# A change to a kernel

A Trainium2 kernel in Tile for eight cores. Each change is traced through the code before it is run; then its result is given, and at the end why.

## The inputs

From the reference program:

~~~python
D_MODEL = 1024
BATCH = 1
SEQ = 256
DEPTH = 1
CHUNK = 64
Q_BLOCK = 128
EPS = 1e-6
ROPE_THETA = 10000.0
DIFF_HEADS = 4
DIFF_HEAD_DIM = 64
DIFF_V_DIM = 2 * DIFF_HEAD_DIM
DIFF_WIDTH = DIFF_HEADS * 2 * DIFF_HEAD_DIM
CONV_WIDTH = 512
CONV_K = 3
N_MEM = 256
MEM_HEADS = 4
MEM_HEAD_DIM = 128
MEM_WIDTH = MEM_HEADS * MEM_HEAD_DIM
N_BRANCH = 3
BRANCH_WIDTH = 512
IN_SIZES = (DIFF_WIDTH, DIFF_WIDTH, DIFF_WIDTH,
            CONV_WIDTH, CONV_WIDTH, CONV_WIDTH,
            MEM_WIDTH, N_BRANCH * D_MODEL)
IN_TOTAL = sum(IN_SIZES)
N_EXPERTS = 32
TOP_K = 4
D_FF = D_MODEL
SWIGLU_LIMIT = 7.0
SWIGLU_ALPHA = 1.702
MOE_BLOCK = 256
kernel_name = "hybrid_diffattn_shortconv_memxattn_moe"
_drawn_inputs = setup_float32
def setup_float32(seed: int = 0) -> dict:
    key = jax.random.key(0)
    ks = jax.random.split(key, 26)
    f32 = jnp.float32
    L, D, E = DEPTH, D_MODEL, N_EXPERTS
    def nrm(k, shape, scale):
        return jax.random.normal(k, shape, f32) * scale
    def gain(k, shape):
        return 1.0 + 0.02 * jax.random.normal(k, shape, f32)
    return {
        "x": nrm(ks[0], (BATCH, SEQ, D), 1.0),
        "mem": nrm(ks[1], (BATCH, N_MEM, D), 1.0),
        "g_mix": gain(ks[2], (L, D)),
        "w_in": nrm(ks[3], (L, D, IN_TOTAL), D ** -0.5),
        "g_q_diff": gain(ks[4], (L, DIFF_HEAD_DIM)),
        "g_k_diff": gain(ks[5], (L, DIFF_HEAD_DIM)),
        "lambda_q1": nrm(ks[6], (L, DIFF_HEAD_DIM), 0.1),
        "lambda_k1": nrm(ks[7], (L, DIFF_HEAD_DIM), 0.1),
        "lambda_q2": nrm(ks[8], (L, DIFF_HEAD_DIM), 0.1),
        "lambda_k2": nrm(ks[9], (L, DIFF_HEAD_DIM), 0.1),
        "g_subln": gain(ks[10], (L, DIFF_V_DIM)),
        "conv_w": nrm(ks[11], (L, CONV_K, CONV_WIDTH), CONV_K ** -0.5),
        "g_mem": gain(ks[12], (L, D)),
        "w_mem_kv": nrm(ks[13], (L, D, 2 * MEM_WIDTH), D ** -0.5),
        "g_q_mem": gain(ks[14], (L, MEM_HEAD_DIM)),
        "g_k_mem": gain(ks[15], (L, MEM_HEAD_DIM)),
        "w_branch": nrm(ks[16], (L, N_BRANCH, BRANCH_WIDTH, D), BRANCH_WIDTH ** -0.5),
        "w_out": nrm(ks[17], (L, D, D), D ** -0.5),
        "g_ffn": gain(ks[18], (L, D)),
        "w_router": nrm(ks[19], (L, D, E), D ** -0.5),
        "b_router": nrm(ks[20], (L, E), 0.01),
        "w_gate_up": nrm(ks[21], (L, E, D, 2 * D_FF), D ** -0.5),
        "b_gate_up": nrm(ks[22], (L, E, 2 * D_FF), 0.02),
        "w_down": nrm(ks[23], (L, E, D_FF, D), D_FF ** -0.5),
        "b_down": nrm(ks[24], (L, E, D), 0.02),
    }
def setup_float32(seed=0):
    import zlib
    import numpy as np
    out = dict(_drawn_inputs(seed))
    spreads = {}
    factors = {'g_q_diff': 17.004,
     'g_k_diff': 11.87,
     'lambda_k2': 30.594,
     'g_mem': 5.829,
     'g_q_mem': 6.568,
     'g_k_mem': 8.0,
     'b_gate_up': 5.922,
     'b_down': 28.596,
     'lambda_q1': 64.0,
     'lambda_k1': 4.483,
     'g_subln': 8.0,
     'g_ffn': 3.321,
     'b_router': 7.161}
    for name, (base, spread) in spreads.items():
        noise = np.random.default_rng([zlib.crc32(name.encode()), seed]).standard_normal(out[name].shape)
        drawn = base * np.exp(spread * noise) if base else spread * noise
        out[name] = __import__('jax').numpy.asarray(drawn.astype(out[name].dtype))
    for name, factor in factors.items():
        out[name] = (out[name] * factor).astype(out[name].dtype)
    return out
def setup_inputs():
    return {k: jnp.asarray(v).astype(jnp.bfloat16) for k, v in setup_float32(0).items()}
~~~

## The kernel

This version passes the check below. Parts that the changes do not touch are left out, as marked.

~~~python
import numpy as np
import concourse.bass as bass
import concourse.tile as tile
from contextlib import ExitStack
from concourse import mybir
BF = mybir.dt.bfloat16
HF = mybir.dt.float16
F32 = mybir.dt.float32
U16 = mybir.dt.uint16
I32 = mybir.dt.int32
ACTF = mybir.ActivationFunctionType
OP = mybir.AluOpType
AX = mybir.AxisListType
ET = mybir.EngineType
ALL8 = ("core_a", "core_b", "hbm")
GROUPS = [list(range(8))]
EPS = 1e-6
CAP = 64
NBUF = 25
def input_shard_spec():
    return {
        "w_branch": (None, None, None, ALL8),
        "w_out": (None, ALL8, None),
        "w_gate_up": (None, ALL8, None, None),
        "b_gate_up": (None, ALL8, None),
        "w_down": (None, ALL8, None, None),
        "b_down": (None, ALL8, None),
    }
def _consts():
# ... lines 30 to 43 left out
    iota = np.tile(np.tile(np.arange(64), 2)[None, :], (128, 1))
# ... lines 45 to 58 left out
def kernel(tc, ins, outs):
    nc = tc.nc
    with tc.manual_schedule(engines={ET.SP}):
        _body(tc, nc, ins, outs[0])
def _body(tc, nc, ins, out):
# ... lines 64 to 74 left out
    V, G, S = nc.vector, nc.gpsimd, nc.scalar
    mmul = nc.tensor.matmul
    sync = nc.sync
    def T(pool, shape, dt, name):
        return pool.tile(shape, dt, name=name)
    def bc(ap, n):
        return ap.partition_broadcast(n)
    with ExitStack() as es:
# ... lines 83 to 110 left out
        S.dma_start(out=x_sb[0][:], in_=x[0:128, :])
# ... lines 112 to 126 left out
        def late_loads(arm):
            G.dma_start(out=cF[:], in_=cf_d[:])
            if arm == 1:
                for i, n in enumerate(["lambda_q1", "lambda_k1", "lambda_q2", "lambda_k2"]):
                    G.dma_start(out=lamv[:, i, :], in_=bc(ins[n][0], 128))
                G.dma_start(out=gsub[:], in_=bc(ins["g_subln"][0], 128))
            if arm == 0:
                G.dma_start(out=rowQ[0:1, :], in_=ins["g_q_mem"][:, :])
                G.dma_start(out=rowQ[1:2, :], in_=ins["g_k_mem"][:, :])
        def later_loads():
            G.dma_start(out=br[:], in_=bc(ins["b_router"][0], 64))
            G.dma_start(out=rowB[:], in_=ins["g_ffn"][0].rearrange("(k p) -> k p", p=128))
            G.dma_start(out=wr[:], in_=ins["w_router"][0].rearrange("(k p) e -> p k e", p=128))
            for m in range(2):
                G.dma_start(out=xown[m * 32:m * 32 + 16, :], in_=x[bass.ds(pid * 16 + m * 128, 16), :])
            G.dma_start(out=sel[:].rearrange("p m t -> p (m t)"), in_=sel_d[bass.ds(pid * 128, 128), :])
            G.dma_start(out=bgu[:], in_=ins["b_gate_up"][0])
            for h in range(2):
                G.dma_start(out=bd[64 * h:64 * h + 4, :], in_=ins["b_down"][0])
        with_cols = lambda t, c0, w: t[:, bass.ds(c0, w)].rearrange("(k p) n -> p k n", p=128)
        sync.dma_start(out=wo[:], in_=ins["w_out"][0])
        sync.dma_start(out=wg[:, :, 0, :], in_=with_cols(w_in, pid * 128 + 3584, 128))
        for arm in tc.Switch({ET.SP: role}, 3):
            if arm == 1:
                for s in (1, 0, 2):
                    sync.dma_start(out=seg[s][:, :, 0:128], in_=with_cols(w_in, (pid & 3) * 128 + 512 * s, 128))
            elif arm == 0:
                for m in range(2):
                    sync.dma_start(out=mem_sb[m][:], in_=mem[m * 128:(m + 1) * 128, :])
                sync.dma_start(out=seg[0][:], in_=with_cols(w_in, (pid & 1) * 256 + 3072, 256))
                sync.dma_start(out=seg[1][:], in_=with_cols(w_kv, (pid & 1) * 256, 256))
                sync.dma_start(out=seg[2][:], in_=with_cols(w_kv, (pid & 1) * 256 + 512, 256))
            else:
                for s in (2, 1, 0):
                    sync.dma_start(out=seg[s][:], in_=with_cols(w_in, (pid & 1) * 256 + 1536 + 512 * s, 256))
        for n in range(1, 3):
            sync.dma_start(out=wg[:, :, n, :], in_=with_cols(w_in, pid * 128 + (3584 + 1024 * n), 128))
        sync.dma_start(out=wb[:], in_=ins["w_branch"][0].rearrange("n (c p) d -> p n c d", p=128))
        order = [(e, c) for e in range(2) for c in range(12)]
        order += [(2, c) for c in range(8)] + [(3, c) for c in range(8)]
        order += [(2, c) for c in range(8, 12)] + [(3, c) for c in range(8, 12)]
        stream = []
        slots = {}
        wsrc = [wpool]
        limit = [33]
        def load_next(after=None):
            if len(slots) >= limit[0]:
                return
            e, c = order[len(slots)]
            t = wsrc[0].tile([128, 2048], BF, name="wc")
            if c < 8:
                dst, src = t[:], ins["w_gate_up"][0, e, c * 128:(c + 1) * 128, :]
            elif e < 3:
                k = 2 * (c - 8)
                dst = t[:].rearrange("p (k d) -> p k d", k=2)
                src = ins["w_down"][0, e, k * 128:(k + 2) * 128, :].rearrange("(k p) d -> p k d", p=128)
            else:
                q = c - 8
                dst = t[:].rearrange("p (k d) -> p k d", k=8)
                src = ins["w_down"][0, e, :, q * 256:(q + 1) * 256].rearrange("(k p) d -> p k d", p=128)
            d = sync.dma_start(out=dst, in_=src)
            if len(stream) >= 3:
                tc.add_manual_dep(d.ins, stream[-3].ins.name,
                                  mybir.DependencyInfo(mybir.DependencyClass.Sync, mybir.DependencyReason.DATA),
                                  reason="bounded prefetch")
            if after is not None:
                tc.add_manual_dep(d.ins, after.ins.name,
                                  mybir.DependencyInfo(mybir.DependencyClass.Sync, mybir.DependencyReason.DATA),
                                  reason="the exchange goes first")
            stream.append(d)
            slots[e, c] = dst
        def load_to(n, after=None):
            while len(slots) < n:
                load_next(after)
        def mark(i):
            fl = G.memset(flag[:, i:i + 1], 0.0)
            tc.keep_in_program_order(fl)
            return fl
        load_to(9)
        idB = cB[:, 0:128]
        upB = cB[:, 128:256]
        foldB = cB[:, 256:384].rearrange("p (m c) -> p m c", m=2)
        e64 = cB[0:64, 384:448]
        oneh = cB[0:4, 448:704]
        identF = cF[:, 0:128]
        iotaF = cF[:, 128:256]
        idH = T(sb, [128, 128], HF, "idH")
        oneB = T(sb, [128, 128], BF, "oneB")
        halfs = T(sb, [128, 8], F32, "halfs")
        V.memset(halfs[:], -0.5)
        V.memset(oneB[:], 1.0)
        def rsqrt(dst, src, n, tmp):
            V.tensor_scalar(tmp, src, 1.0 / n, EPS, OP.mult, OP.add)
            G.tensor_tensor(dst, tmp, halfs[0:dst.shape[0], 0:dst.shape[-1]], OP.pow)
        wrF = T(sb, [128, 8, 32], F32, "wrF")
        brF = T(sb, [64, 32], F32, "brF")
        colA = T(sb, [128, 8], F32, "colA")
        colB = T(sb, [128, 8], F32, "colB")
        hT = T(p1, [128, 8, 256], HF, "hT")
        th = T(p1, [128, 3, 256], HF, "th")
        ysend = T(p1, [128, 512], BF, "ysend")
        Y = T(p1, [128, 8, 512], BF, "Y")
        part = T(p1, [128, 2, 1024], BF, "part")
        V.memset(ysend[:], 0.0)
        def col_of(row, n, dst, ps):
            rT = ps.tile([128, 128], BF, name="rT")
            nc.tensor.transpose(rT[:, 0:n], row[0:n, :], idB[0:n, 0:n])
            V.tensor_copy(dst, rT[:, 0:dst.shape[-1]])
        def norm_squares(pool, src, ss, m, tag):
            jA = T(pool, [128, 512], BF, "jA%d" % m + tag)
            jV = T(pool, [128, 512], BF, "jV%d" % m + tag)
            S.activation(jA[:], src[m][:, 0:512], ACTF.Square, accum_out=ss[:, m, 0:1])
            V.scalar_tensor_tensor(jV[:], src[m][:, 512:1024], 1.0, src[m][:, 512:1024], OP.mult, OP.mult, accum_out=ss[:, m, 1:2])
        def norm_scale(pool, ss, tag):
            s1 = T(pool, [128, 2], F32, "s1" + tag)
            r = T(pool, [128, 2], F32, "r" + tag)
            V.tensor_tensor(s1[:], ss[:, :, 0], ss[:, :, 1], OP.add)
            rsqrt(r[:], s1[:], 1024, s1[:])
            return r
        def norm_diag(pool, r, tag):
            dg = T(pool, [128, 2, 2, 128], BF, "dg" + tag)
            for m in range(2):
                V.tensor_scalar(dg[:, m, 0, :], idB, r[:, m:m + 1], None, OP.mult)
                V.scalar_tensor_tensor(dg[:, m, 1, :], idB, r[:, m:m + 1], dg[:, m, 0, :], OP.mult, OP.subtract)
            return dg
        def norm_transpose(src, dg, gcol, dst, ps, ks=range(8), wu=None, wn=256):
            for k in ks:
                xt = ps.tile([128, 256], F32, name="xt")
                if wu is not None:
                    mmul(wu[:, 0:wn], lhsT=junk[:, 0:128], rhs=junk[:, 0:wn], start=True, stop=True)
                for m in range(2):
                    for h in range(2):
                        mmul(xt[:, m * 128:(m + 1) * 128], lhsT=src[m][:, k * 128:(k + 1) * 128], rhs=dg[:, m, h, :], start=h == 0, stop=h == 1)
                if k % 2 == 0:
                    S.mul(dst[:, k, :], xt[:], gcol[:, k:k + 1])
                else:
                    V.tensor_scalar(dst[:, k, :], xt[:], gcol[:, k:k + 1], None, OP.mult)
        def keep_warm(ps, n, name="wu"):
            wu = ps.tile([128, 512], F32, name=name)
            for _ in range(n):
                mmul(wu[:], lhsT=junk[:, 0:128], rhs=junk[:], start=True, stop=True)
        def gates(ps, names=("gp0", "gp1")):
            for n in range(3):
                gp = ps.tile([128, 256], F32, name=names[n % 2])
                for k in range(8):
                    mmul(gp[:], lhsT=wg[:, k, n, :], rhs=hT[:, k, :], start=k == 0, stop=k == 7)
                S.activation(th[:, n, :], gp[:], ACTF.Tanh, scale=0.5)
# ... lines 274 to 278 left out
        for arm in tc.Switch(dis, 3):
            with tc.sbuf_pool(name="ar%d" % arm, bufs=1) as ar:
                with tc.psum_pool(name="psa%d" % arm, bufs=1) as ps, tc.psum_pool(name="psx%d" % arm, bufs=4) as psx:
# ... lines 282 to 289 left out
                    wu = ps.tile([128, 512], F32, name="wu")
                    for _ in range(2 if arm == 1 else 6):
                        mmul(wu[:], lhsT=junk[:, 0:128], rhs=junk[:], start=True, stop=True)
                    col_of(rowA[:], 8, colA[:], ps)
# ... lines 294 to 297 left out
                    if arm == 0:
                        norm_squares(ar, mem_sb, ssm, 1, "m")
                        rm = norm_scale(ar, ssm, "m")
                    norm_transpose(x_sb, dgx, colA, hT, psx, range(0, 4), wu, 512 if arm == 0 else 256)
                    if arm == 0:
                        dgm = norm_diag(ar, rm, "m")
                    norm_transpose(x_sb, dgx, colA, hT, psx, range(4, 8), wu, 512 if arm == 0 else 256)
                    if arm != 1:
                        colR = T(ar, [128, 12], F32, "colR")
                        col_of((rowM if arm == 0 else rowC)[:], 16, colR[:], ps)
                memT_of = None
                if arm == 0:
# ... lines 310 to 313 left out
                elif arm == 0:
                    _memattn(tc, nc, ar, hT, memT, memT_of, seg, colR, identF, idB, idH, ysend, rsqrt, part, rowQ, idB, later_loads, gates)
                else:
                    _conv(tc, nc, ar, hT, seg, colR, pid, ysend)
                if arm == 2:
# ... lines 319 to 321 left out
        with tc.collective(replica_groups=GROUPS, shared_outs=[Y[:]], sems=1) as cc:
# ... lines 323 to 325 left out
            cc.wait_inc(s, inc, acquire=[Y[:]])
        load_to(14, sent)
        P2 = T(sb, [128, 2048], BF, "P2")
        mT = T(p1, [128, 256], BF, "mT")
        with tc.psum_pool(name="ps1", bufs=1) as ps:
# ... lines 331 to 333 left out
            cB_ps = ps.tile([128, 8], BF, name="cBp")
            nc.tensor.transpose(cB_ps[:], rowB[:], idB[0:8, 0:8])
            V.tensor_copy(colB[:], cB_ps[:])
            pr = []
            chunks = [[Y[:, h, 0:256] for h in (4, 5, 2, 3)],
                      [Y[:, 6 + h // 2, (h % 2) * 256:(h % 2) * 256 + 256] for h in range(4)],
                      [Y[:, h // 2, (h % 2) * 256:(h % 2) * 256 + 256] for h in range(4)]]
            for n in range(3):
                bo = ps.tile([128, 256], F32, name="bo%d" % n)
# ... lines 343 to 350 left out
        with tc.psum_pool(name="ps1b", bufs=1) as ps:
            for m in range(2):
                for hf in range(2):
                    wp = ps.tile([128, 512], F32, name="wp%d%d" % (m, hf))
                    mmul(wp[:], lhsT=mT[:, m * 128:(m + 1) * 128], rhs=wo[:, hf * 512:(hf + 1) * 512], start=True, stop=True)
                    dst = part[:, m, hf * 512:(hf + 1) * 512]
                    if hf == 0:
                        S.mul(dst, wp[:], 0.5)
                    else:
                        V.tensor_scalar(dst, wp[:], 0.5, None, OP.mult)
            keep_warm(ps, 16)
        with tc.collective(replica_groups=GROUPS, shared_outs=[P2[:]], sems=1) as cc:
# ... lines 363 to 366 left out
            cc.wait_inc(s, inc, acquire=[P2[:]])
        load_to(22, sent)
        p1s.close()
        p2 = es.enter_context(tc.sbuf_pool(name="p2", bufs=1))
# ... lines 371 to 373 left out
        HU = T(sb, [128, 2, 1024], U16, "HU")
        GU = T(sb, [128, 2, 64], U16, "GU")
        H = HU[:].bitcast(HF)
        x2s = T(p2, [128, 1024], BF, "x2s")
        psA = es.enter_context(tc.psum_pool(name="psA", bufs=1))
        acc = [[psA.tile([128, 512], F32, name="acc%d%d" % (m, hf)) for hf in range(2)] for m in range(2)]
        with tc.psum_pool(name="ps2", bufs=1) as ps, tc.sbuf_pool(name="own", bufs=1) as ow:
            xt = ps.tile([128, 8, 64], F32, name="x2T")
            xq = [ps.tile([64, 512], F32, name="xq%d" % hf) for hf in range(2)]
            lg = ps.tile([64, 32], F32, name="lg")
# ... lines 384 to 395 left out
            with tc.manual_schedule(engines={ET.PE, ET.Activation, ET.DVE}):
# ... lines 397 to 412 left out
                for k in range(0, 8, 4):
                    V.tensor_tensor(xg[:, k:k + 4, :], xt[:, k:k + 4, :], colB[:, k:k + 4].unsqueeze(2).broadcast_to([128, 4, 64]), OP.mult)
                for k in range(8):
                    mmul(lg[:], lhsT=xg[:, k, :], rhs=wrF[:, k, :], start=k == 0, stop=k == 7)
                for hf in range(2):
                    S.mul(send[:, hf * 512:(hf + 1) * 512], xq[hf][:], r[:])
                V.scalar_tensor_tensor(lgs[:], lg[:], r[:], brF[:], OP.mult, OP.add)
                V.max(top[:], lgs[:])
# ... lines 421 to 436 left out
        with tc.collective(replica_groups=GROUPS, shared_outs=[HU[:], GU[:]], sems=2) as cc:
# ... lines 438 to 443 left out
            for i, dst in enumerate((HU, GU)):
                cc.wait_inc(cc.sems[i], inc[i], acquire=[dst[:]])
        load_to(NBUF, sent)
        wpool2 = es.enter_context(tc.sbuf_pool(name="wp2", bufs=6))
        wsrc[0] = wpool2
        load_to(NBUF + 6, sent)
        wsrc[0] = wpool
        xgA = T(p2, [128, 8, CAP], HF, "xgA")
        xgB = T(p2, [128, 8, 3 * CAP], HF, "xgB")
        GT = T(p2, [128, 4, 2, 128], HF, "GT")
        gT4 = T(p2, [128, 2, 128], HF, "gT4")
        go = T(p2, [128, 2, 4], F32, "go")
        goW = T(p2, [128, 2, 128], HF, "goW")
        key = T(p2, [128, 2, 4], F32, "key")
        PA = T(p2, [128, 2, CAP], HF, "PA")
        PB = T(p2, [128, 2, 3, CAP], HF, "PB")
        Pg = T(p2, [128, 2, 4, 2 * CAP], HF, "Pg")
        mkB = T(p2, [128, 2, 4], BF, "mkB")
        full = T(p2, [128, 4], F32, "full")
        most = T(p2, [128, 1], F32, "most")
        over = T(p2, [128, 1], I32, "over")
        kb = T(p2, [128, 2, 3], F32, "kb")
        off = T(p2, [128, 2, 4], F32, "off")
        pieces = ((0, 768), (768, 256))
        po = [T(p2, [128, 2, n], BF, "po%d" % i) for i, (_, n) in enumerate(pieces)]
        P3 = [T(p2, [128, 2 * n], BF, "P3%d" % i) for i, (_, n) in enumerate(pieces)]
        fin = [T(p2, [64, n], BF, "fin%d" % i) for i, (_, n) in enumerate(pieces)]
        O = [T(p2, [128, 2, n], BF, "O%d" % i) for i, (_, n) in enumerate(pieces)]
        yb = [T(p2, [128, 256], BF, "yb%d" % q) for q in range(4)]
        G.memset(goW[:], 0.0)
        for q in range(4):
            G.memset(yb[q][:], 0.0)
        gall = GU[:].bitcast(F32)
        with tc.psum_pool(name="psE", bufs=1) as ps, tc.sbuf_pool(name="ex", bufs=2) as xp:
            V.tensor_copy(go[:], gall[:, :, bass.ds(pid * 4, 4)])
            V.tensor_scalar(mkB[:], go[:], 0.0, None, OP.is_gt)
            V.tensor_scalar(off[:], mkB[:], -1000.0, 1000.0, OP.mult, OP.add)
            pp = ps.tile([128, 3, 4], F32, name="py")
            mmul(pp[:, 0, :], lhsT=upB, rhs=mkB[:, 0, :], start=True, stop=True)
            mmul(pp[:, 1, :], lhsT=upB, rhs=mkB[:, 1, :], start=True, stop=False)
            mmul(pp[:, 1, :], lhsT=oneB[:], rhs=mkB[:, 0, :], start=False, stop=True)
            for m in range(2):
                mmul(pp[:, 2, :], lhsT=oneB[:], rhs=mkB[:, m, :], start=m == 0, stop=m == 1)
            keep_warm(ps, 2, "pg")
            V.tensor_tensor(key[:], pp[:, 0:2, :], off[:], OP.add)
            for m in range(2):
                V.tensor_scalar(PA[:, m, :], iotaF[:, 0:CAP], key[:, m, 0:1], None, OP.is_equal)
            V.tensor_scalar(full[:], pp[:, 2, :], float(CAP), 0.0, OP.is_gt, OP.add, accum_out=most[:])
            gx = [ps.tile([128, 4, CAP], F32, name=n) for n in ("gtp", "pu")]
            for k in range(8):
                for m in range(2):
                    mmul(gx[k // 4][:, k % 4, :], lhsT=H[:, m, k * 128:(k + 1) * 128], rhs=PA[:, m, :], start=k % 4 == 0 and m == 0, stop=m == 1,
                         skip_group_check=True)
            keep_warm(ps, 2, "pg")
            for i in range(2):
                V.tensor_tensor(xgA[:, 4 * i:4 * i + 4, :], gx[i][:], colB[:, 4 * i:4 * i + 4].unsqueeze(2).broadcast_to([128, 4, CAP]), OP.mult)
            for e in range(1, 4):
                for m in range(2):
                    V.tensor_scalar(PB[:, m, e - 1, :], iotaF[:, 0:CAP], key[:, m, e:e + 1], None, OP.is_equal)
            V.tensor_scalar(over[:], most[:], 1.0, None, OP.min)
            for h in range(2):
                G.tensor_copy(goW[:, :, 64 * h:64 * h + 4], go[:])
            for e in range(4):
                for m in range(2):
                    G.tensor_scalar(Pg[:, m, e, :], iotaF[:], key[:, m, e:e + 1], go[:, m, e:e + 1], OP.is_equal, OP.mult)
            acts = {}
            def gate_up_act(e):
                W = [slots[e, c] for c in range(8)]
                xe = (lambda k: xgA[:, k, :]) if e == 0 else (lambda k: xgB[:, k, (e - 1) * CAP:e * CAP])
                pg = ps.tile([128, 8, CAP], F32, name="pg")
                pu = [ps.tile([128, 4, CAP], F32, name=n) for n in ("pu", "gtp")]
                def bias(t, c0, n):
                    for f in range(n):
                        mmul(t[:, f, :], lhsT=bgu[:, c0 + f * 128:c0 + (f + 1) * 128], rhs=oneh[:, e * CAP:(e + 1) * CAP],
                             start=f == 0, stop=False, skip_group_check=True)
                def rows(t, c0, n, k):
                    for f in range(n):
                        mmul(t[:, f, :], lhsT=W[k][:, c0 + f * 128:c0 + (f + 1) * 128], rhs=xe(k), start=False, stop=k == 7,
                             skip_group_check=True)
                def part_of(t, c0, n, free=False):
                    bias(t, c0, n)
                    for k in range(8):
                        rows(t, c0, n, k)
                        if free:
                            load_next()
                parts = ((pg, 0, 8), (pu[0], 1024, 4), (pu[1], 1536, 4))
                if e == 0:
                    for t, c0, n in parts:
                        bias(t, c0, n)
                    for k in range(8):
                        for t, c0, n in parts:
                            rows(t, c0, n, k)
                        load_next()
                    gather_rest()
                else:
                    part_of(*parts[0])
                    part_of(*parts[1])
                gm = xp.tile([128, 8, CAP], HF, name="gm")
                um = xp.tile([128, 8, CAP], HF, name="um")
                tt = xp.tile([128, 8, CAP], HF, name="tt")
                t1 = xp.tile([128, 8, CAP], HF, name="t1")
                ac = acts[e] = xp.tile([128, 8, CAP], BF, name="ac")
                V.tensor_scalar(gm[:], pg[:], 7.0, None, OP.min)
                S.activation(tt[:], gm[:], ACTF.Tanh, scale=0.851)
                for i in range(2):
                    if i == 1 and e:
                        part_of(*parts[2], True)
                    fs = slice(4 * i, 4 * i + 4)
                    V.tensor_scalar(um[:, fs, :], pu[i][:], 7.0, -7.0, OP.min, OP.max)
                    V.scalar_tensor_tensor(t1[:, fs, :], um[:, fs, :], 1.0, gm[:, fs, :], OP.add, OP.mult)
                    V.scalar_tensor_tensor(ac[:, fs, :], tt[:, fs, :], 1.0, t1[:, fs, :], OP.add, OP.mult)
            def gather_rest():
                for kk in range(4):
                    gx = ps.tile([128, 2, 3 * CAP], F32, name=("gtp", "py")[kk % 2])
                    for k in range(2):
                        for m in range(2):
                            mmul(gx[:, k, :], lhsT=H[:, m, (kk * 2 + k) * 128:(kk * 2 + k + 1) * 128],
                                 rhs=PB[:, m, :, :].rearrange("p e c -> p (e c)"), start=m == 0, stop=m == 1)
                    S.mul(xgB[:, kk * 2, :], gx[:, 0, :], colB[:, kk * 2:kk * 2 + 1])
                    V.tensor_scalar(xgB[:, kk * 2 + 1, :], gx[:, 1, :], colB[:, kk * 2 + 1:kk * 2 + 2], None, OP.mult)
            def combine_tables():
                gtp = ps.tile([128, 4, 2, 128], HF, name="gtp")
                for e in range(4):
                    for m in range(2):
                        nc.tensor.transpose(gtp[:, e, m, :], Pg[:, m, e, :], idH[:])
                S.copy(GT[:], gtp[:])
                g4p = ps.tile([128, 2, 128], HF, name="py")
                for m in range(2):
                    nc.tensor.transpose(g4p[:, m, :], goW[:, m, :], idH[:])
                S.copy(gT4[:], g4p[:])
                for m in range(2):
                    for hf in range(2):
                        mmul(acc[m][hf][:], lhsT=gT4[64 * hf:64 * hf + 4, m, :], rhs=bd[64 * hf:64 * hf + 4, hf * 512:(hf + 1) * 512],
                             start=False, stop=False, skip_group_check=True)
            def down_combine(e):
                py = ps.tile([128, 512], F32, name="py")
                for f in range(8):
                    for hf in range(2):
                        mmul(py[hf * 64:(hf + 1) * 64, :], lhsT=acts[e][:, f, :], rhs=slots[e, 8 + f // 2][:, f % 2, hf * 512:(hf + 1) * 512],
                             start=f == 0, stop=f == 7, skip_group_check=True)
                    if f % 2:
                        load_next()
                ye = xp.tile([128, 512], BF, name="ye")
                S.mul(ye[:], py[:], 0.5)
                for m in range(2):
                    for hf in range(2):
                        mmul(acc[m][hf][:], lhsT=GT[hf * 64:(hf + 1) * 64, e, m, :], rhs=ye[hf * 64:(hf + 1) * 64, :],
                             start=False, stop=False, skip_group_check=True)
            gate_up_act(0)
            combine_tables()
            down_combine(0)
            gate_up_act(1)
            down_combine(1)
            gate_up_act(2)
            four = (ET.PE, ET.Activation, ET.DVE, ET.Pool)
            beyond = nc.values_load(over[0:1, 0:1], engines=four, min_val=0, max_val=1)
            scr = [wpool.tile([128, 2048], BF, name="wc") for _ in range(5)]
            sps = [ps.tile([128, 512], F32, name=n) for n in ("pg", "pu", "py")]
            sgt = ps.tile([128, 4, 128], HF, name="gtp")
            def overflow():
                REST = 192
                wX = [scr[0][:, h * 1024:(h + 1) * 1024].rearrange("p (k f) -> p k f", k=8) for h in range(2)]
                wD = scr[1][:].rearrange("p (k d) -> p k d", k=2)
                xs = scr[2][:, 0:1536].bitcast(HF).rearrange("p (k c) -> p k c", k=8)
                ax = scr[3][:, 0:1536].rearrange("p (f c) -> p f c", f=8)
                yx = [scr[3][:, 1536:2048], scr[2][:, 1536:2048]]
                PS = scr[4][:, 0:384].bitcast(HF).rearrange("p (m c) -> p m c", m=2)
                PGS = scr[4][:, 384:768].bitcast(HF).rearrange("p (m c) -> p m c", m=2)
                GTS = scr[4][:, 768:1280].bitcast(HF).rearrange("p (s m t) -> p s m t", s=2, m=2)
                gm, um, tt, t1 = [scr[4][:, 1280 + i * REST:1280 + (i + 1) * REST].bitcast(HF) for i in range(4)]
                chunks = ((0, 128), (128, 64))
                for e in range(4):
                    for b in range(3):
                        V.tensor_scalar(kb[:, :, b], key[:, :, e], -float(CAP + 64 * b), None, OP.add)
                    for m in range(2):
                        for b in range(3):
                            V.tensor_scalar(PS[:, m, b * 64:(b + 1) * 64], iotaF[:, 0:64], kb[:, m, b:b + 1], None, OP.is_equal)
                        V.tensor_scalar(PGS[:, m, :], PS[:, m, :], go[:, m, e:e + 1], None, OP.mult)
                    for k in range(8):
                        gx = sps[1][:, 0:REST]
                        for m in range(2):
                            mmul(gx, lhsT=H[:, m, k * 128:(k + 1) * 128], rhs=PS[:, m, :], start=m == 0, stop=m == 1)
                        V.tensor_scalar(xs[:, k, :], gx, colB[:, k:k + 1], None, OP.mult)
                    for c, (c0, n) in enumerate(chunks):
                        for m in range(2):
                            nc.tensor.transpose(sgt[0:n, 2 * c + m, :], PGS[:, m, c0:c0 + n], idH[:])
                            V.tensor_copy(GTS[0:n, c, m, :], sgt[0:n, 2 * c + m, :])
                    for f in range(8):
                        for h in range(2):
                            c0 = h * 1024 + f * 128
                            G.dma_start(out=wX[h], in_=ins["w_gate_up"][0, e, :, c0:c0 + 128].rearrange("(k p) f -> p k f", p=128))
                            t = sps[0][:, h * REST:(h + 1) * REST]
                            for b in range(3):
                                mmul(t[:, b * 64:(b + 1) * 64], lhsT=bgu[:, c0:c0 + 128], rhs=oneh[:, e * 64:(e + 1) * 64],
                                     start=h == 0 and b == 0, stop=False, skip_group_check=True)
                            for k in range(8):
                                mmul(t, lhsT=wX[h][:, k, :], rhs=xs[:, k, :], start=False, stop=k == 7, skip_group_check=True)
                        V.tensor_scalar(gm, sps[0][:, 0:REST], 7.0, None, OP.min)
                        S.activation(tt, gm, ACTF.Tanh, scale=0.851)
                        V.tensor_scalar(um, sps[0][:, REST:2 * REST], 7.0, -7.0, OP.min, OP.max)
                        V.scalar_tensor_tensor(t1, um, 1.0, gm, OP.add, OP.mult)
                        V.scalar_tensor_tensor(ax[:, f, :], tt, 1.0, t1, OP.add, OP.mult)
                    for c, (c0, n) in enumerate(chunks):
                        for fp in range(4):
                            G.dma_start(out=wD, in_=ins["w_down"][0, e, fp * 256:(fp + 1) * 256, :].rearrange("(k p) d -> p k d", p=128))
                            for j in range(2):
                                f = 2 * fp + j
                                for hf in range(2):
                                    mmul(sps[1 + hf][0:n, :], lhsT=ax[:, f, c0:c0 + n], rhs=wD[:, j, hf * 512:(hf + 1) * 512],
                                         start=f == 0, stop=f == 7, skip_group_check=True)
                        for hf in range(2):
                            S.mul(yx[hf][0:n, :], sps[1 + hf][0:n, :], 0.5)
                        for m in range(2):
                            for hf in range(2):
                                mmul(acc[m][hf][:], lhsT=GTS[0:n, c, m, :], rhs=yx[hf][0:n, :], start=False, stop=False, skip_group_check=True)
            for arm in tc.Switch({t: beyond for t in four}, 2):
                if arm == 1:
                    overflow()
            limit[0] = 48
            load_to(48)
            gate_up_act(3)
            down_combine(2)
            e, ac = 3, acts[3]
            with tc.manual_schedule(engines={ET.PE, ET.Activation, ET.DVE, ET.SP}):
                with tc.collective(replica_groups=GROUPS, shared_outs=[P3[0][:], P3[1][:], O[0][:], O[1][:]], sems=4) as cc:
                    inc = [0] * 4
                    pys = {}
                    def down(q):
                        py = pys[q] = ps.tile([128, 128], F32, name=("py", "pu", "pg", "py")[q])
                        for f in range(8):
                            for h in range(2):
                                mmul(py[h * 64:(h + 1) * 64, :], lhsT=ac[:, f, :], rhs=slots[e, 8 + q][:, f, h * 128:(h + 1) * 128],
                                     start=f == 0, stop=f == 7, skip_group_check=True)
                        S.mul(yb[q][0:64, 0:128], py[0:64, :], 0.5)
                        V.tensor_scalar(yb[q][64:128, 128:256], py[64:128, :], 0.5, None, OP.mult)
                    def combine(q):
                        hf, c1 = q // 2, (q % 2) * 256
                        for m in range(2):
                            mmul(acc[m][hf][:, c1:c1 + 256], lhsT=GT[:, e, m, :], rhs=yb[q][:], start=False, stop=True, skip_group_check=True)
                    def warm(n):
                        wu = ps.tile([128, 512], F32, name="gtp")
                        for _ in range(n):
                            mmul(wu[:], lhsT=junk[:, 0:128], rhs=junk[:], start=True, stop=True)
                    def leave(q):
                        hf, c1 = q // 2, (q % 2) * 256
                        i, c2 = (0, q * 256) if q < 3 else (1, 0)
                        S.copy(po[i][:, 0, c2:c2 + 256], acc[0][hf][:, c1:c1 + 256])
                        V.tensor_copy(po[i][:, 1, c2:c2 + 256], acc[1][hf][:, c1:c1 + 256])
                        if q >= 2:
                            inc[i] = cc.remote_dma_broadcast_einops(P3[i][:], po[i][:].rearrange("p m d -> p (m d)"), remote_sem=cc.sems[i],
                                                                    rearrange="R (S p) f -> S (R p) f")
                    down(0)
                    warm(1)
                    down(1)
                    combine(0)
                    warm(1)
                    down(2)
                    leave(0)
                    combine(1)
                    leave(1)
                    combine(2)
                    leave(2)
                    warm(1)
                    down(3)
                    combine(3)
                    leave(3)
                    warm(2)
                    for i, (c0, n) in enumerate(pieces):
                        cc.wait_inc(cc.sems[i], inc[i], acquire=[P3[i][:]])
                        for c in range(0, n, 512):
                            w = min(512, n - c)
                            fq = ps.tile([64, w], F32, name=("gtp", "pu", "pg")[2 * i + (c > 0)])
                            for m in range(2):
                                mmul(fq[:], lhsT=foldB[:, m, :], rhs=P3[i][:, m * n + c:m * n + c + w], start=m == 0, stop=m == 1)
                            if i == 0:
                                (S.copy if c == 0 else V.tensor_copy)(fin[i][:, c:c + w], fq[:])
                            else:
                                S.copy(fin[i][:, 0:128], fq[:, 0:128])
                                V.tensor_copy(fin[i][:, 128:256], fq[:, 128:256])
                        for m in range(2):
                            inc[2 + i] += cc.remote_dma_broadcast_einops(O[i][:, m, :], fin[i][m * 32:m * 32 + 16, :],
                                                                         remote_sem=cc.sems[2 + i], repeat="R p f -> S (R p) f")
                    for i in range(2):
                        cc.wait_inc(cc.sems[2 + i], inc[2 + i], acquire=[O[i][:]])
                for i, (c0, n) in enumerate(pieces):
                    sync.dma_start(out=out[0].rearrange("(m p) d -> p m d", p=128)[:, :, c0:c0 + n], in_=O[i][:])
def _diff(tc, nc, ar, hT, seg, gqk, gsub, lamv, cs, identF, idB, ysend, rsqrt, later_loads, gates):
    V, G, S = nc.vector, nc.gpsimd, nc.scalar
    mmul = nc.tensor.matmul
    def T(shape, dt, name):
        return ar.tile(shape, dt, name=name)
# ... lines 735 to 749 left out
    with tc.psum_pool(name="pd", bufs=1) as ps:
        pq = [ps.tile([128, 3, 128], F32, name="pq%d" % m) for m in range(2)]
# ... lines 752 to 755 left out
        def rope(m):
            for s in range(2):
                pv = pq[m][:, s, :].rearrange("p (c d) -> p c d", c=2)
                V.tensor_tensor(tA[:, m, s], pv, ca[:, m, s, :].unsqueeze(1).broadcast_to([128, 2, 64]), OP.mult)
                for hh in range(2):
                    V.tensor_tensor(tB[:, m, s, :, hh * 32:hh * 32 + 32], pv[:, :, 32 - hh * 32:64 - hh * 32],
                                    sa[:, m, s, hh * 32:hh * 32 + 32].unsqueeze(1).broadcast_to([128, 2, 32]), OP.mult)
            V.tensor_tensor(fl(tA, m), fl(tA, m), fl(tB, m), OP.add)
        def squares(m):
            V.reduce_sum(st[:, m, :], sqt[:, m], axis=AX.X)
            rsqrt(rs[:, m, :], st[:, m, :], 64, st[:, m, :])
        def scaled(m):
            V.tensor_tensor(fl(tA, m), fl(tA, m), rs[:, m, :].unsqueeze(2).broadcast_to([128, 4, 64]), OP.mult)
            pt = ps.tile([128, 2, 128], F32, name="pt%d" % m)
            for s in range(2):
                nc.tensor.transpose(pt[:, s, :], tA[:, m, s].rearrange("p c d -> p (c d)"), identF)
            S.copy(qT[:, :, m, :], pt[:])
# ... lines 773 to 786 left out
    with tc.psum_pool(name="pd2", bufs=1) as ps:
# ... lines 788 to 793 left out
        scb = [ps.tile([128, 2, 512], F32, name="sc%d" % m) for m in range(2)]
# ... lines 795 to 815 left out
        for m in range(2):
# ... lines 817 to 822 left out
            pa[m] = ps.tile([128, 2, 128], BF, name="pa%d" % m)
# ... lines 824 to 826 left out
        for m in range(2):
            S.copy(aT[:, m:2 * m + 1, :], pa[m][:, 0:m + 1, :])
            po[m] = ps.tile([128, 128], F32, name="po%d" % m)
# ... lines 830 to 835 left out
        py = ps.tile([128, 256], BF, name="pa0")
        for m in range(2):
            V.scalar_tensor_tensor(y[:, m, :], po[m][:], ro[:, m:m + 1], gs[:], OP.mult, OP.mult)
            nc.tensor.transpose(py[:, m * 128:(m + 1) * 128], y[:, m, :], idB)
        S.copy(ysend[:, 0:256], py[:])
def _memattn(tc, nc, ar, hT, memT, memT_of, seg, colR, identF, idB, idH, ysend, rsqrt, part, rowQ, idB_, later_loads, gates):
    V, G, S = nc.vector, nc.gpsimd, nc.scalar
    mmul = nc.tensor.matmul
    def T(shape, dt, name):
        return ar.tile(shape, dt, name=name)
# ... lines 846 to 849 left out
    with tc.psum_pool(name="pm", bufs=1) as ps:
        pp = [ps.tile([128, 2, 2, 128], F32, name="mp%d" % i) for i in range(2)]
        pv = ps.tile([128, 2, 256], F32, name="mpv")
        def project(i, t, sg):
            for m in range(2):
                for k in range(8):
                    mmul(pp[i][:, m].rearrange("p a d -> p (a d)"), lhsT=t[:, k, m * 128:(m + 1) * 128], rhs=seg[sg][:, k, :], start=k == 0, stop=k == 7)
        st = T([128, 2, 2, 2], F32, "mst")
        rs = T([128, 2, 2, 2], F32, "mrs")
        def squares(i):
            sq = part[:, i, :].bitcast(F32)
            S.activation(sq, pp[i][:].rearrange("p m a d -> p (m a d)"), ACTF.Square)
            V.reduce_sum(st[:, i].rearrange("p m a -> p (m a)"), sq.rearrange("p (m d) -> p m d", m=4), axis=AX.X)
            rsqrt(rs[:, i].rearrange("p m a -> p (m a)"), st[:, i].rearrange("p m a -> p (m a)"), 128, st[:, i].rearrange("p m a -> p (m a)"))
        def scaled(i):
# ... lines 865 to 867 left out
            for m in range(2):
                pt = ps.tile([128, 2, 128], F32, name="mpt%d" % m)
# ... lines 870 to 872 left out
                if i == 1:
                    S.mul(dst, pt[:], gc[:])
                else:
                    S.copy(dst, pt[:])
        project(0, hT, 0)
# ... lines 878 to 883 left out
        gqk_t = ps.tile([128, 16], BF, name="mpt0")
# ... lines 885 to 895 left out
    with tc.psum_pool(name="pm2", bufs=1) as ps:
# ... lines 897 to 899 left out
        for j in range(2):
            sc = scs[j] = ps.tile([128, 2, 256], F32, name="msc%d" % j)
# ... lines 902 to 908 left out
        for j in range(2):
            V.reciprocal(sm[:, j, :], sm[:, j, :])
            pTT = pTTs[j] = ps.tile([128, 2, 2, 128], HF, name="pTT%d" % j)
# ... lines 912 to 917 left out
        for j in range(2):
            pT = T([128, 2, 256], HF, "mpT%d" % j)
            S.copy(pT[:].rearrange("p k q -> p (k q)"), pTTs[j][:].rearrange("p k m q -> p (k m q)"))
            po = ps.tile([128, 256], F32, name="mpo%d" % j)
# ... lines 922 to 925 left out
def _conv(tc, nc, ar, hT, seg, colp, pid, ysend):
    V, G, S = nc.vector, nc.gpsimd, nc.scalar
    mmul = nc.tensor.matmul
    cw = ar.tile([128, 3, 2], F32, name="cw")
    for k in range(3):
        V.tensor_copy(cw[:, k, :], colp[:, bass.ds((pid & 1) * 2 + 4 * k, 2)])
    u = ar.tile([128, 2, 258], F32, name="u")
    V.memset(u[:, :, 0:2], 0.0)
    chs = ar.tile([128, 2, 256], F32, name="chs")
    t = ar.tile([128, 2, 256], F32, name="ct")
    with tc.psum_pool(name="pc", bufs=1) as ps:
        pc = [ps.tile([128, 2, 256], F32, name="pc%d" % s) for s in range(3)]
# ... lines 938 to 951 left out
~~~

## The check

Each version is built for the chip and then run in the instruction-level simulator with its race detector on. The run must end, and the outputs must be finite and agree with the reference within bounds. A version can fail by a data race, a semaphore race, a deadlock, NaN or inf, wrong values, a read of memory that it has not written, or a refusal by the build. The simulator fills memory that was never written with NaN and refuses most reads of bytes that still belong to an earlier tile. Tile gives a tile its slot at its first write; tiles of one tag take their slots in the order in which the code first writes them, while other ready work may be reordered; a deadlock over slots is found when the kernel is built.

## Change 1, to the kernel above

~~~diff
--- before.py
+++ after.py
@@ -202,7 +202,7 @@
             fl = G.memset(flag[:, i:i + 1], 0.0)
             tc.keep_in_program_order(fl)
             return fl
-        load_to(9)
+        load_to(10)
         idB = cB[:, 0:128]
         upB = cB[:, 128:256]
         foldB = cB[:, 256:384].rearrange("p (m c) -> p m c", m=2)
@@ -507,11 +507,11 @@
                 for m in range(2):
                     G.tensor_scalar(Pg[:, m, e, :], iotaF[:], key[:, m, e:e + 1], go[:, m, e:e + 1], OP.is_equal, OP.mult)
             acts = {}
-            def gate_up_act(e):
+            def gate_up_act(e, ac=None):
                 W = [slots[e, c] for c in range(8)]
                 xe = (lambda k: xgA[:, k, :]) if e == 0 else (lambda k: xgB[:, k, (e - 1) * CAP:e * CAP])
                 pg = ps.tile([128, 8, CAP], F32, name="pg")
-                pu = [ps.tile([128, 4, CAP], F32, name=n) for n in ("pu", "gtp")]
+                pu = [ps.tile([128, 4, CAP], F32, name=n) for n in ("pu", "gtp" if e else "py")]
                 def bias(t, c0, n):
                     for f in range(n):
                         mmul(t[:, f, :], lhsT=bgu[:, c0 + f * 128:c0 + (f + 1) * 128], rhs=oneh[:, e * CAP:(e + 1) * CAP],
@@ -534,7 +534,6 @@
                         for t, c0, n in parts:
                             rows(t, c0, n, k)
                         load_next()
-                    gather_rest()
                 else:
                     part_of(*parts[0])
                     part_of(*parts[1])
@@ -542,9 +541,11 @@
                 um = xp.tile([128, 8, CAP], HF, name="um")
                 tt = xp.tile([128, 8, CAP], HF, name="tt")
                 t1 = xp.tile([128, 8, CAP], HF, name="t1")
-                ac = acts[e] = xp.tile([128, 8, CAP], BF, name="ac")
+                ac = acts[e] = ac or xp.tile([128, 8, CAP], BF, name="ac")
                 V.tensor_scalar(gm[:], pg[:], 7.0, None, OP.min)
                 S.activation(tt[:], gm[:], ACTF.Tanh, scale=0.851)
+                if e == 0:
+                    gather_rest()
                 for i in range(2):
                     if i == 1 and e:
                         part_of(*parts[2], True)
@@ -554,20 +555,20 @@
                     V.scalar_tensor_tensor(ac[:, fs, :], tt[:, fs, :], 1.0, t1[:, fs, :], OP.add, OP.mult)
             def gather_rest():
                 for kk in range(4):
-                    gx = ps.tile([128, 2, 3 * CAP], F32, name=("gtp", "py")[kk % 2])
+                    gx = ps.tile([128, 2, 3 * CAP], F32, name=("gtp", "pg")[kk % 2])
                     for k in range(2):
                         for m in range(2):
                             mmul(gx[:, k, :], lhsT=H[:, m, (kk * 2 + k) * 128:(kk * 2 + k + 1) * 128],
                                  rhs=PB[:, m, :, :].rearrange("p e c -> p (e c)"), start=m == 0, stop=m == 1)
                     S.mul(xgB[:, kk * 2, :], gx[:, 0, :], colB[:, kk * 2:kk * 2 + 1])
-                    V.tensor_scalar(xgB[:, kk * 2 + 1, :], gx[:, 1, :], colB[:, kk * 2 + 1:kk * 2 + 2], None, OP.mult)
+                    S.mul(xgB[:, kk * 2 + 1, :], gx[:, 1, :], colB[:, kk * 2 + 1:kk * 2 + 2])
             def combine_tables():
                 gtp = ps.tile([128, 4, 2, 128], HF, name="gtp")
                 for e in range(4):
                     for m in range(2):
                         nc.tensor.transpose(gtp[:, e, m, :], Pg[:, m, e, :], idH[:])
                 S.copy(GT[:], gtp[:])
-                g4p = ps.tile([128, 2, 128], HF, name="py")
+                g4p = ps.tile([128, 2, 128], HF, name="pu")
                 for m in range(2):
                     nc.tensor.transpose(g4p[:, m, :], goW[:, m, :], idH[:])
                 S.copy(gT4[:], g4p[:])
@@ -594,9 +595,9 @@
             down_combine(0)
             gate_up_act(1)
             down_combine(1)
-            gate_up_act(2)
             four = (ET.PE, ET.Activation, ET.DVE, ET.Pool)
             beyond = nc.values_load(over[0:1, 0:1], engines=four, min_val=0, max_val=1)
+            ac2 = xp.tile([128, 8, CAP], BF, name="ac")
             scr = [wpool.tile([128, 2048], BF, name="wc") for _ in range(5)]
             sps = [ps.tile([128, 512], F32, name=n) for n in ("pg", "pu", "py")]
             sgt = ps.tile([128, 4, 128], HF, name="gtp")
@@ -659,6 +660,7 @@
             for arm in tc.Switch({t: beyond for t in four}, 2):
                 if arm == 1:
                     overflow()
+                gate_up_act(2, ac2)
             limit[0] = 48
             load_to(48)
             gate_up_act(3)
~~~

### Trace

1. Hunks in order.
 - `load_to(9)` becomes `load_to(10)`: one more weight tile, tag "wc", before the first exchange.
 - `gate_up_act(e, ac=None)`: optional output tile. For e == 0 the third part moves from PSUM tag "gtp" to "py".
 - `gather_rest()` leaves the matmul loop and runs after the Tanh.
 - `ac or xp.tile(...)`: the allocation is skipped when a tile is passed.
 - `gather_rest` uses tags "gtp" and "pg"; both scalings are `S.mul`.
 - `g4p` moves from "py" to "pu".
 - `gate_up_act(2)` leaves the straight line; `ac2` is allocated before the Switch, and `gate_up_act(2, ac2)` runs in both arms.

2. Extra load. Index 9 is order (0, 9), so `k = 2`, rows 256 to 511 of `w_down`, as `[128, 2, 1024]` into a `[128, 2048]` tile. It waits on `stream[-3]`, index 6, issued earlier on SP. `load_to(14, sent)` then issues 10 to 13. The tile total is unchanged, with `NBUF = 25`. The load needs no later instruction, so this closes.

3. PSUM space in psE. `acc` holds four banks; tags "py", "pg", "gtp", "pu" hold one each. The third part at e = 0 is 4 x 64 x 4 = 1024 bytes; `gx` in `gather_rest` is 2 x 192 x 4 = 1536 bytes; `g4p` is 2 x 128 x 2 = 512 bytes. Each fits a 2 KiB bank.

4. Can expert 0 wait on its own banks? `pp` in "py" is read by `key` and `full`, then free. The xgA gather holds "gtp" and "pu" until the two `xgA` multiplies. Expert 0 then writes "pg", "pu", "py". `gm` reads "pg" and frees it.
 - kk = 0 takes "gtp", free since xgA.
 - kk = 1 takes "pg", after `gm`.
 - kk = 2 takes "gtp" after two `S.mul` reads; kk = 3 takes "pg" likewise.
 The `um` reads of "pu" and "py" need nothing from the gather except engine turn. `combine_tables` takes "gtp" after kk = 2, and `g4p` takes "pu" after `um` i = 0. `down_combine(0)` takes "py" after `um` i = 1. Every release comes before its waiter in program order; no cycle.

5. Accumulation bits. The Trainium skill's PSUM page states that a `first_mm` clears the bits of its whole bank on the quadrants it writes. Expert 0's three groups interleave over k, but in three separate banks, and each bank gets one start at f == 0 of `bias`. In a gather bank, k = 0 completes both m before k = 1 starts, in disjoint columns, so the later clear loses no partial sum.

6. New `S.mul` operand. Input `gx[:, 1, :]` is PSUM float32, the scale is a `[128, 1]` column of `colB`, the output fp16 SBUF. It is the form of the neighbouring line for even columns, and the ScalarE page allows a per-partition scale and PSUM reads. All of `xgB`, indices 0, 2, 4, 6 and 1, 3, 5, 7, is written before `gate_up_act(1)` reads it.

7. Loads inside the arms. Does `part_of(*parts[2], True)` issue SP transfers in an arm, although SP is absent from `four`, and twice in the trace? `load_to(NBUF + 6)` leaves 31 slots. `gate_up_act(0)` calls `load_next` eight times: the first two make 33, and `limit = [33]` stops the rest. In either arm `len(slots) >= limit[0]` returns at once. Indices 24 to 31 are (2, 0) to (2, 7), so `W` has all eight entries. Index 31 reuses a wpool slot freed by expert 0, which ran earlier.

8. Loads after the Switch. `load_to(48)` adds 33 to 47, fifteen wpool tiles. Before it come 27 wpool tiles and five `scr` tiles. Those fifteen are wpool tiles 32 to 46; before the Switch all of the 25 slots but those of indices 24, 31 and 32 hold weights of experts 0 and 1. Their readers finish before the Switch, so SP does not need expert 2 for these slots. `limit[0] = 48` is set after both arms are traced.

9. `ac2`. Tag "ac" has two slots: `acts[0]` and `acts[1]`. `ac2` needs one at its first write, in arm 0, and `down_combine(0)` has already read `acts[0]`. Both arms write both halves of the same tile, and `acts[2]` names it either way. `down_combine(2)` therefore reads written bytes whichever arm runs. `acts[3]` takes the slot freed by `down_combine(1)`. The same shape appears with `hT`, created outside `tc.Switch(dis, 3)` and first written inside its arms.

10. Tags written inside the arms. In arm 0, expert 2 writes "pg", "pu", "gtp" and the xp tags. In arm 1, `overflow()` first writes `sps` and `sgt`, then expert 2 writes fresh tiles of "pg", "pu", "gtp". Although `sps` is created before the arms, slots go at first write, so `sps` takes its slots in arm 1. Is `sps[0]` finished before expert 2 in arm 1? Its last read is `um` for e = 3, f = 7. `sps[1]` ends with the last `S.mul(yx[0]...)`, and `sgt` with the last `GTS` copy. All precede expert 2's first matmul in arm 1. The remaining question is whether the Switch balances releases between an executed and a skipped arm. The original already has `gate_up_act(3)` reuse "pg" after an arm-only `sps`, and arms sharing `hT`, which exercise that join; the precise release placement inside an arm is not printed.

11. xp tags. gm, um, tt, t1 have two slots: experts 0 and 1, then expert 2 in either arm, then expert 3. All readers of each are within the same `gate_up_act`, so a slot is freed before the next writer needs it.

12. Register and engines. `over` is written long before `values_load`, and moving the call ahead of expert 2 changes no operand. Expert 2 uses PE, Activation and DVE, all in `four`. Its weight transfers were queued on SP outside the Switch, so PE's waits on them can be met in either arm. `acc` accumulation order shifts only around `overflow()`, where addition into disjoint terms remains complete.

13. Weighing. No printed line yields a lost partial sum, a missing writer or a slot cycle. The riskiest new access is the arm-1 write of tag "pg" by expert 2 straight after `sps[0]`; it is closed by `V.tensor_scalar(um, sps[0][:, REST:2 * REST], ...)` being that tile's last reader earlier in the arm. What remains is a slot deadlock at build if releases of tiles created outside an arm were deferred past it. The forecast is a pass.

Verdict before the run: it passes the check (chance of passing: 73 in 100).

### Result

The version passed the check.

## Why change 1 passed

A near version read memory that it had not written, or went out of bounds:

~~~text
concourse.bass_interp.WorkerFailure: Worker process crashed during simulation: 1 (exit code 1), 2 (exit code 1), 3 (exit code 1), 4 (exit code 1), 5 (exit code 1), 6 (exit code 1), 7 (exit code 1), 8 (exit code 1)
Worker 1 raised RuntimeError: Attempt to read data for sbuf tensor ac_3505 (id: 242) accessed memory that's potentially conflicting with
- ac_2037 (line 544, id: 237)
(The other workers' errors are in this exception's `raised`, and on stderr.)
~~~

From that version to this one:

~~~diff
--- before.py
+++ after.py
@@ -508,5 +508,5 @@
                     G.tensor_scalar(Pg[:, m, e, :], iotaF[:], key[:, m, e:e + 1], go[:, m, e:e + 1], OP.is_equal, OP.mult)
             acts = {}
-            def gate_up_act(e):
+            def gate_up_act(e, ac=None):
                 W = [slots[e, c] for c in range(8)]
                 xe = (lambda k: xgA[:, k, :]) if e == 0 else (lambda k: xgB[:, k, (e - 1) * CAP:e * CAP])
@@ -542,5 +542,5 @@
                 tt = xp.tile([128, 8, CAP], HF, name="tt")
                 t1 = xp.tile([128, 8, CAP], HF, name="t1")
-                ac = acts[e] = xp.tile([128, 8, CAP], BF, name="ac")
+                ac = acts[e] = ac or xp.tile([128, 8, CAP], BF, name="ac")
                 V.tensor_scalar(gm[:], pg[:], 7.0, None, OP.min)
                 S.activation(tt[:], gm[:], ACTF.Tanh, scale=0.851)
@@ -598,4 +598,5 @@
             four = (ET.PE, ET.Activation, ET.DVE, ET.Pool)
             beyond = nc.values_load(over[0:1, 0:1], engines=four, min_val=0, max_val=1)
+            ac2 = xp.tile([128, 8, CAP], BF, name="ac")
             scr = [wpool.tile([128, 2048], BF, name="wc") for _ in range(5)]
             sps = [ps.tile([128, 512], F32, name=n) for n in ("pg", "pu", "py")]
@@ -660,5 +661,5 @@
                 if arm == 1:
                     overflow()
-                gate_up_act(2)
+                gate_up_act(2, ac2)
             limit[0] = 48
             load_to(48)
~~~

The most fragile point is the read after the join, in `down_combine(2)`: `lhsT=acts[e][:, f, :]`. The Switch body is traced once per arm, so `gate_up_act(2, ac2)` is traced twice, and `acts[2]` keeps the last assignment. `ac2 = xp.tile([128, 8, CAP], BF, name="ac")` stands before the Switch, and `ac = acts[e] = ac or xp.tile(...)` hands that one tile to both arms. Each arm writes both `fs` halves, so whichever arm runs, the tile read after the join is the tile that was written.

The near version called `gate_up_act(2)` in each arm without a tile. Each trace made its own "ac", and `acts[2]` named arm 1's. If arm 0 runs, the read names a tile which that run did not write. The message fits: the read of `ac_3505` (id 242) meets bytes of `ac_2037` (id 237). Five ids apart equals one `gate_up_act` set of gm, um, tt, t1, ac, so the two are likely arm 1's and arm 0's tiles; the message does not name the arms.

The deciding rule comes from the check, which refuses a read of bytes that still belong to an earlier tile, together with the code's rebinding of `acts[2]`. The new PSUM tags bring no cycle: `gather_rest` takes "pg" only after `gm` has read it.

On a chip. No chip run of this version is shown, and a pass in the simulator leaves that open.

The trace in hindsight. The forecast was right. Step 9 decided it: `acts[2]` "names it either way". Step 12 is false where it says "acc accumulation order shifts only around `overflow()`": it does not shift at all, since `gate_up_act(2)` writes no `acc` and `down_combine(2)` stands after the Switch before and after the change. Step 13 ranked the "pg" write in arm 1 as riskiest; the near run puts the risk at the "ac" tile read after the join. Step 1 is false where it says that `gather_rest()` leaves the matmul loop: before the change it stood after the `for k in range(8)` loop, in the `e == 0` branch, and was called once. Step 4 grants the `um` reads an engine turn from the gather that they do not need, since `gather_rest` now issues only `mmul` and `S.mul`, while `um` runs on `V`. The counts in step 8 assume 25 slots in `wpool`, whose creation is left out. The result settles the doubt of steps 10 and 13 about deferred releases: the build found no slot deadlock.

To carry over. When a call that allocates a tile moves into the arms of a Switch and its result is read after the join, check that every arm writes one tile allocated before the Switch, not a tile made anew per arm with only the last one remembered.
